# Wide-form projection step: how the high-part and low-part activation products are issued into one PSUM bank

A Trainium2 kernel in Tile, reviewed for correctness before it was run.

## The reference

~~~python
import jax, jax.numpy as jnp
from jax import lax
import numpy as np
D_MODEL = 2048
BATCH = 1
SEQ = 256
DEPTH = 2
N_EVEN = (DEPTH + 1) // 2
N_ODD = DEPTH // 2
GLA_HEADS = 4
GLA_DK = 128
GLA_DV = 256
GLA_GATE_RANK = 16
GLA_TAU = 16.0
GLA_CHUNK = 64
DIL_PAIRS = ((128, 1), (512, 4), (2048, 16))
DIL_GROUPS = len(DIL_PAIRS)
DIL_HEADS = 4
DIL_HEAD_DIM = 128
DIL_BLOCK = 128
MLSTM_HEADS = 4
MLSTM_DQK = 128
MLSTM_DV = 256
MLSTM_CONV = 4
MLSTM_CHUNK = 64
MLA_HEADS = 8
MLA_Q_RANK = 512
MLA_KV_RANK = 512
MLA_NOPE = 128
MLA_ROPE = 64
MLA_DV = 128
ROPE_THETA = 10000.0
ATTN_BLOCK = 128
FFN_HIDDEN = -((-8 * D_MODEL) // (3 * 256)) * 256
DEEPNORM_ALPHA = (2.0 * DEPTH) ** 0.25
DEEPNORM_BETA = (8.0 * DEPTH) ** -0.25
GLA_QK_W = GLA_HEADS * GLA_DK
GLA_V_W = GLA_HEADS * GLA_DV
DIL_W = DIL_GROUPS * DIL_HEADS * DIL_HEAD_DIM
EVEN_SPLITS = (GLA_QK_W, GLA_QK_W, GLA_V_W, GLA_GATE_RANK, GLA_V_W, DIL_W, DIL_W, DIL_W)
EVEN_IN = sum(EVEN_SPLITS)
EVEN_OUT = GLA_V_W + DIL_HEADS * DIL_HEAD_DIM
MQK_W = MLSTM_HEADS * MLSTM_DQK
MV_W = MLSTM_HEADS * MLSTM_DV
ODD_SPLITS = (MQK_W, MQK_W, MV_W, MLSTM_HEADS, MLSTM_HEADS, MV_W, MLA_Q_RANK, MLA_KV_RANK, MLA_ROPE)
ODD_IN = sum(ODD_SPLITS)
ODD_OUT = MV_W + MLA_HEADS * MLA_DV
kernel_name = 'hybrid_gla_dilated_mlstm_mla_deepnorm'
F32 = jnp.float32
def _split(y, sizes):
    return jnp.split(y, np.cumsum(sizes)[:-1].tolist(), axis=-1)
def layer_norm(x, g, b, eps=1e-5):
    xf = x.astype(F32)
    mu = jnp.mean(xf, -1, keepdims=True)
    var = jnp.mean(jnp.square(xf - mu), -1, keepdims=True)
    return ((xf - mu) * lax.rsqrt(var + eps) * g.astype(F32) + b.astype(F32)).astype(x.dtype)
def head_layer_norm(x, g, eps=1e-5):
    xf = x.astype(F32)
    mu = jnp.mean(xf, -1, keepdims=True)
    var = jnp.mean(jnp.square(xf - mu), -1, keepdims=True)
    return (xf - mu) * lax.rsqrt(var + eps) * g.astype(F32)
def rms_norm(x, g, eps=1e-6):
    xf = x.astype(F32)
    return (xf * lax.rsqrt(jnp.mean(xf * xf, -1, keepdims=True) + eps) * g.astype(F32)).astype(x.dtype)
def swiglu(x, w_gu, w_d):
    gate, up = jnp.split(x @ w_gu, 2, axis=-1)
    return (jax.nn.silu(gate) * up) @ w_d
def gla(q, k, v, g1, w_g2, b_g):
    B_, S_, H, dk = q.shape
    dv = v.shape[-1]
    L = GLA_CHUNK
    N = S_ // L
    log_a = jax.nn.log_sigmoid((g1 @ w_g2 + b_g).astype(F32)) / GLA_TAU
    log_a = log_a.reshape(B_, N, L, H, dk)
    q = (q.astype(F32) * dk ** -0.5).reshape(B_, N, L, H, dk)
    k = k.astype(F32).reshape(B_, N, L, H, dk)
    v = v.astype(F32).reshape(B_, N, L, H, dv)
    b = jnp.cumsum(log_a, axis=2)
    b_last = b[:, :, -1]
    q_dec = q * jnp.exp(b)
    k_inv = k * jnp.exp(-b)
    k_end = k * jnp.exp(b_last[:, :, None] - b)
    tril = jnp.tril(jnp.ones((L, L), dtype=bool))
    scores = jnp.where(tril, jnp.einsum('bnihd,bnjhd->bnhij', q_dec, k_inv), 0.0)
    o_intra = jnp.einsum('bnhij,bnjhe->bnihe', scores, v)
    s_loc = jnp.einsum('bnjhd,bnjhe->bnhde', k_end, v)
    def step(state, inp):
        decay, s_c = inp
        return state * decay[..., None] + s_c, state
    init = jnp.zeros((B_, H, dk, dv), F32)
    _, s_prev = lax.scan(step, init, (jnp.moveaxis(jnp.exp(b_last), 1, 0), jnp.moveaxis(s_loc, 1, 0)))
    s_prev = jnp.moveaxis(s_prev, 0, 1)
    o_inter = jnp.einsum('bnihd,bnhde->bnihe', q_dec, s_prev)
    return (o_intra + o_inter).reshape(B_, S_, H, dv)
def dilated_branch(q, k, v, window, dilation):
    B_, S_, H, Dh = q.shape
    span = window // dilation
    blk = DIL_BLOCK
    unit = dilation * blk
    S_pad = -((-S_) // unit) * unit
    nb = S_pad // unit
    def regroup(t):
        t = jnp.pad(t, ((0, 0), (0, S_pad - S_), (0, 0), (0, 0)))
        t = jnp.moveaxis(t.reshape(B_, S_pad // dilation, dilation, H, Dh), 2, 1)
        return t.reshape(B_, dilation, nb, blk, H, Dh)
    def with_prev(t):
        prev = jnp.pad(t, ((0, 0), (0, 0), (1, 0), (0, 0), (0, 0), (0, 0)))[:, :, :-1]
        return jnp.concatenate([prev, t], axis=3)
    qg = regroup(q)
    kb = with_prev(regroup(k))
    vb = with_prev(regroup(v))
    s = jnp.einsum('bdnihe,bdnjhe->bdnhij', qg, kb).astype(F32) * Dh ** -0.5
    qi = jnp.arange(blk)[:, None] + blk
    kj = jnp.arange(2 * blk)[None, :]
    rel = qi - kj
    band = (rel >= 0) & (rel <= span)
    no_prev = (jnp.arange(nb) == 0)[:, None, None] & (kj < blk)[None]
    valid = band[None] & ~no_prev
    s = jnp.where(valid[:, None], s, -jnp.inf)
    m = jnp.max(s, -1, keepdims=True)
    p = jnp.exp(s - m)
    den = jnp.sum(p, -1, keepdims=True)
    o = jnp.einsum('bdnhij,bdnjhe->bdnihe', p / den, vb.astype(F32))
    lse = jnp.swapaxes((m + jnp.log(den))[..., 0], 3, 4)
    def ungroup(t):
        t = t.reshape((B_, dilation, S_pad // dilation) + t.shape[4:])
        t = jnp.moveaxis(t, 1, 2)
        return t.reshape((B_, S_pad) + t.shape[3:])[:, :S_]
    return ungroup(o), ungroup(lse)
def causal_conv(u, w, b):
    C = u.shape[-1]
    K = w.shape[0]
    out = lax.conv_general_dilated(u, w[:, None, :].astype(u.dtype), window_strides=(1,),
                                   padding=[(K - 1, 0)], dimension_numbers=('NWC', 'WIO', 'NWC'),
                                   feature_group_count=C)
    return out + b
def mlstm(q, k, v, i_pre, f_pre):
    B_, S_, H, dk = q.shape
    dv = v.shape[-1]
    L = MLSTM_CHUNK
    N = S_ // L
    q = q.astype(F32).reshape(B_, N, L, H, dk)
    k = (k.astype(F32) * dk ** -0.5).reshape(B_, N, L, H, dk)
    v = v.astype(F32).reshape(B_, N, L, H, dv)
    log_f = jax.nn.log_sigmoid(f_pre.astype(F32)).reshape(B_, N, L, H)
    log_i = i_pre.astype(F32).reshape(B_, N, L, H)
    b = jnp.cumsum(log_f, axis=2)
    b_last = b[:, :, -1]
    a = b_last[:, :, None] - b + log_i
    m_loc = jnp.max(a, axis=2)
    w = jnp.exp(a - m_loc[:, :, None])
    c_loc = jnp.einsum('bnjh,bnjhd,bnjhe->bnhde', w, k, v)
    n_loc = jnp.einsum('bnjh,bnjhd->bnhd', w, k)
    def step(carry, inp):
        c, n, m = carry
        g, cl, nl, ml = inp
        m_new = jnp.maximum(g + m, ml)
        s_old = jnp.exp(g + m - m_new)
        s_new = jnp.exp(ml - m_new)
        c_new = c * s_old[..., None, None] + cl * s_new[..., None, None]
        n_new = n * s_old[..., None] + nl * s_new[..., None]
        return (c_new, n_new, m_new), (c, n, m)
    init = (jnp.zeros((B_, H, dk, dv), F32), jnp.zeros((B_, H, dk), F32), jnp.zeros((B_, H), F32))
    xs = (jnp.moveaxis(b_last, 1, 0), jnp.moveaxis(c_loc, 1, 0), jnp.moveaxis(n_loc, 1, 0), jnp.moveaxis(m_loc, 1, 0))
    _, (c_prev, n_prev, m_prev) = lax.scan(step, init, xs)
    c_prev = jnp.moveaxis(c_prev, 0, 1)
    n_prev = jnp.moveaxis(n_prev, 0, 1)
    m_prev = jnp.moveaxis(m_prev, 0, 1)
    inter_log = b + m_prev[:, :, None, :]
    d_log = b[:, :, :, None, :] - b[:, :, None, :, :] + log_i[:, :, None, :, :]
    tril = jnp.tril(jnp.ones((L, L), dtype=bool))
    d_log = jnp.where(tril[:, :, None], d_log, -jnp.inf)
    m_t = jnp.maximum(inter_log, jnp.max(d_log, axis=3))
    dmat = jnp.exp(d_log - m_t[:, :, :, None, :])
    qk = jnp.einsum('bnihd,bnjhd->bnijh', q, k) * dmat
    inter_scale = jnp.exp(inter_log - m_t)
    num = (jnp.einsum('bnijh,bnjhe->bnihe', qk, v)
           + inter_scale[..., None] * jnp.einsum('bnihd,bnhde->bnihe', q, c_prev))
    nq = jnp.sum(qk, axis=3) + inter_scale * jnp.einsum('bnihd,bnhd->bnih', q, n_prev)
    den = jnp.maximum(jnp.abs(nq), jnp.exp(-m_t))
    return (num / den[..., None]).reshape(B_, S_, H, dv)
def rope(x, cos, sin):
    half = x.shape[-1] // 2
    x1, x2 = x[..., :half], x[..., half:]
    return jnp.concatenate([x1 * cos - x2 * sin, x1 * sin + x2 * cos], axis=-1)
def causal_latent_attention(q_nope, q_rope, k_nope, k_rope, v):
    B_, S_, H, _ = q_nope.shape
    nb = S_ // ATTN_BLOCK
    scale = (MLA_NOPE + MLA_ROPE) ** -0.5
    k_pos = jnp.arange(S_)
    def blocks(t):
        return jnp.moveaxis(t.reshape((B_, nb, ATTN_BLOCK) + t.shape[2:]), 1, 0)
    def one_block(args):
        qn, qr, i = args
        s = (jnp.einsum('bihd,bjhd->bhij', qn, k_nope)
             + jnp.einsum('bihr,bjr->bhij', qr, k_rope)).astype(F32) * scale
        q_pos = i * ATTN_BLOCK + jnp.arange(ATTN_BLOCK)
        s = jnp.where(k_pos[None, :] <= q_pos[:, None], s, -jnp.inf)
        p = jax.nn.softmax(s, axis=-1)
        return jnp.einsum('bhij,bjhe->bihe', p.astype(v.dtype), v)
    o = lax.map(one_block, (blocks(q_nope), blocks(q_rope), jnp.arange(nb)))
    return jnp.moveaxis(o, 0, 1).reshape(B_, S_, H, v.shape[-1])
def mixer_even(x, w_in, gla_wg2, gla_bg, gla_norm_g, w_o):
    B_, S_, _ = x.shape
    gq, gk, gv, gg, gr, dq, dk, dv = _split(x @ w_in, EVEN_SPLITS)
    o_a = gla(gq.reshape(B_, S_, GLA_HEADS, GLA_DK), gk.reshape(B_, S_, GLA_HEADS, GLA_DK),
              gv.reshape(B_, S_, GLA_HEADS, GLA_DV), gg, gla_wg2, gla_bg)
    o_a = rms_norm(o_a, gla_norm_g) * jax.nn.silu(gr.reshape(B_, S_, GLA_HEADS, GLA_DV).astype(F32))
    grp = (B_, S_, DIL_GROUPS, DIL_HEADS, DIL_HEAD_DIM)
    dq, dk, dv = dq.reshape(grp), dk.reshape(grp), dv.reshape(grp)
    outs = []
    lses = []
    for g, (window, dilation) in enumerate(DIL_PAIRS):
        o_g, lse_g = dilated_branch(dq[:, :, g], dk[:, :, g], dv[:, :, g], window, dilation)
        outs.append(o_g)
        lses.append(lse_g)
    wts = jax.nn.softmax(jnp.stack(lses, 0), axis=0)
    o_b = jnp.sum(wts[..., None] * jnp.stack(outs, 0), axis=0)
    o = jnp.concatenate([o_a.reshape(B_, S_, -1), o_b.reshape(B_, S_, -1)], axis=-1)
    return o.astype(x.dtype) @ w_o
def mixer_odd(x, cos, sin, w_in, conv_w, conv_b, mlstm_bi, mlstm_bf, mlstm_norm_g,
              mla_qnorm_g, mla_kvnorm_g, mla_wuq, mla_wukv, w_o):
    B_, S_, _ = x.shape
    cq, ck, cv, ci, cf, co, mq, mkv, mkr = _split(x @ w_in, ODD_SPLITS)
    qk = jax.nn.silu(causal_conv(jnp.concatenate([cq, ck], -1), conv_w, conv_b))
    cq, ck = jnp.split(qk, 2, axis=-1)
    h = mlstm(cq.reshape(B_, S_, MLSTM_HEADS, MLSTM_DQK), ck.reshape(B_, S_, MLSTM_HEADS, MLSTM_DQK),
              cv.reshape(B_, S_, MLSTM_HEADS, MLSTM_DV), ci + mlstm_bi, cf + mlstm_bf)
    o_c = jax.nn.sigmoid(co.reshape(B_, S_, MLSTM_HEADS, MLSTM_DV).astype(F32)) * head_layer_norm(h, mlstm_norm_g)
    q = (rms_norm(mq, mla_qnorm_g) @ mla_wuq).reshape(B_, S_, MLA_HEADS, MLA_NOPE + MLA_ROPE)
    q_nope, q_rope = q[..., :MLA_NOPE], q[..., MLA_NOPE:]
    q_rope = rope(q_rope, cos[:, :, None, :], sin[:, :, None, :]).astype(q.dtype)
    kv = (rms_norm(mkv, mla_kvnorm_g) @ mla_wukv).reshape(B_, S_, MLA_HEADS, MLA_NOPE + MLA_DV)
    k_nope, v = kv[..., :MLA_NOPE], kv[..., MLA_NOPE:]
    k_rope = rope(mkr, cos, sin).astype(mkr.dtype)
    o_d = causal_latent_attention(q_nope, q_rope, k_nope, k_rope, v)
    o = jnp.concatenate([o_c.reshape(B_, S_, -1).astype(x.dtype), o_d.reshape(B_, S_, -1).astype(x.dtype)], axis=-1)
    return o @ w_o
def setup_inputs(seed: int = 0) -> dict:
    key = jax.random.key(seed)
    ks = iter(jax.random.split(key, 32))
    def nrm(shape, fan_in, scale=1.0):
        return jax.random.normal(next(ks), shape, F32) * (scale * fan_in ** -0.5)
    def gain(shape):
        return 1.0 + 0.02 * jax.random.normal(next(ks), shape, F32)
    def small(shape, s=0.02):
        return s * jax.random.normal(next(ks), shape, F32)
    ne, no = N_EVEN, N_ODD
    x = jax.random.normal(next(ks), (BATCH, SEQ, D_MODEL), F32)
    positions = (jax.random.randint(next(ks), (BATCH, 1), 0, 1024, dtype=jnp.int32)
                 + jnp.arange(SEQ, dtype=jnp.int32)[None, :])
    return {
        'x': x,
        'positions': positions,
        'even_w_in': nrm((ne, D_MODEL, EVEN_IN), D_MODEL),
        'even_gla_wg2': nrm((ne, GLA_GATE_RANK, GLA_QK_W), GLA_GATE_RANK),
        'even_gla_bg': small((ne, GLA_QK_W), 0.1),
        'even_gla_norm_g': gain((ne, GLA_DV)),
        'even_w_o': nrm((ne, EVEN_OUT, D_MODEL), EVEN_OUT, DEEPNORM_BETA),
        'odd_w_in': nrm((no, D_MODEL, ODD_IN), D_MODEL),
        'odd_conv_w': nrm((no, MLSTM_CONV, 2 * MQK_W), MLSTM_CONV),
        'odd_conv_b': small((no, 2 * MQK_W)),
        'odd_mlstm_bi': small((no, MLSTM_HEADS), 0.1),
        'odd_mlstm_bf': jnp.linspace(3.0, 6.0, MLSTM_HEADS, dtype=F32)[None, :] + small((no, MLSTM_HEADS), 0.01),
        'odd_mlstm_norm_g': gain((no, MLSTM_DV)),
        'odd_mla_qnorm_g': gain((no, MLA_Q_RANK)),
        'odd_mla_kvnorm_g': gain((no, MLA_KV_RANK)),
        'odd_mla_wuq': nrm((no, MLA_Q_RANK, MLA_HEADS * (MLA_NOPE + MLA_ROPE)), MLA_Q_RANK),
        'odd_mla_wukv': nrm((no, MLA_KV_RANK, MLA_HEADS * (MLA_NOPE + MLA_DV)), MLA_KV_RANK),
        'odd_w_o': nrm((no, ODD_OUT, D_MODEL), ODD_OUT, DEEPNORM_BETA),
        'ln1_g': gain((DEPTH, D_MODEL)),
        'ln1_b': small((DEPTH, D_MODEL)),
        'ffn_wgu': nrm((DEPTH, D_MODEL, 2 * FFN_HIDDEN), D_MODEL),
        'ffn_wd': nrm((DEPTH, FFN_HIDDEN, D_MODEL), FFN_HIDDEN, DEEPNORM_BETA),
        'ln2_g': gain((DEPTH, D_MODEL)),
        'ln2_b': small((DEPTH, D_MODEL)),
    }
def reference(x, positions, even_w_in, even_gla_wg2, even_gla_bg, even_gla_norm_g, even_w_o,
              odd_w_in, odd_conv_w, odd_conv_b, odd_mlstm_bi, odd_mlstm_bf, odd_mlstm_norm_g,
              odd_mla_qnorm_g, odd_mla_kvnorm_g, odd_mla_wuq, odd_mla_wukv, odd_w_o,
              ln1_g, ln1_b, ffn_wgu, ffn_wd, ln2_g, ln2_b):
    inv_freq = ROPE_THETA ** (-jnp.arange(0, MLA_ROPE, 2, dtype=F32) / MLA_ROPE)
    angles = positions.astype(F32)[..., None] * inv_freq
    cos, sin = jnp.cos(angles), jnp.sin(angles)
    for l in range(DEPTH):
        j = l // 2
        if l % 2 == 0:
            h = mixer_even(x, even_w_in[j], even_gla_wg2[j], even_gla_bg[j], even_gla_norm_g[j], even_w_o[j])
        else:
            h = mixer_odd(x, cos, sin, odd_w_in[j], odd_conv_w[j], odd_conv_b[j], odd_mlstm_bi[j],
                          odd_mlstm_bf[j], odd_mlstm_norm_g[j], odd_mla_qnorm_g[j], odd_mla_kvnorm_g[j],
                          odd_mla_wuq[j], odd_mla_wukv[j], odd_w_o[j])
        x = layer_norm(DEEPNORM_ALPHA * x + h, ln1_g[l], ln1_b[l])
        x = layer_norm(DEEPNORM_ALPHA * x + swiglu(x, ffn_wgu[l], ffn_wd[l]), ln2_g[l], ln2_b[l])
    return x
_drawn_inputs = setup_inputs
def setup_inputs(seed=0):
    import zlib
    import numpy as np
    out = dict(_drawn_inputs(seed))
    spreads = {}
    factors = {'even_gla_wg2': 3.163,
     'even_gla_bg': 7.48,
     'even_gla_norm_g': 8.0,
     'odd_conv_b': 8.0,
     'odd_mlstm_bi': 64.0,
     'odd_mlstm_norm_g': 53.275,
     'odd_mla_qnorm_g': 8.0,
     'odd_mla_kvnorm_g': 8.0}
    for name, (base, spread) in spreads.items():
        noise = np.random.default_rng([zlib.crc32(name.encode()), seed]).standard_normal(out[name].shape)
        drawn = base * np.exp(spread * noise) if base else spread * noise
        out[name] = __import__('jax').numpy.asarray(drawn.astype(out[name].dtype))
    for name, factor in factors.items():
        out[name] = (out[name] * factor).astype(out[name].dtype)
    return out
~~~

## The kernel before

This version passed the check below.

Parts that the change does not touch are left out, as marked.

~~~python
import math
from contextlib import ExitStack
import numpy as np
import concourse.bass as bass
import concourse.tile as tile
from concourse import mybir
F32 = mybir.dt.float32
F32R = mybir.dt.float32r
I32 = mybir.dt.int32
U32 = mybir.dt.uint32
AF = mybir.ActivationFunctionType
ALU = mybir.AluOpType
AX = mybir.AxisListType
P = 128
TOK = 256
D = 2048
KD = D // P
FFN = 5632
NF = FFN // P
ALPHA = 4.0 ** 0.25
NEG = -3.0e38
UPC = 8
SPLIT_BUFS = 4
THETA = 10000.0
XW = TOK + 64
MOVE = 32
STREAMED = {"e": ((144, 320), (848, 128)), "o": ((144, 64), (224, 32), (464, 192)), "f": (), "g": ()}
# ... lines 28 to 34 left out
UNITS = {
# ... lines 36 to 48 left out
CST, CST_W = _layout([
    ("ident", 128), ("on128", 128), ("on2048", 128), ("first", 4), ("invf", 1),
])
CSE, CSE_W = _layout([("cum", 128), ("keep", 128), ("dil", 1152)])
CSO, CSO_W = _layout([
    ("ones", 128), ("perm", 128), ("dup", 128), ("sel", 512), ("triu", 128), ("caus", 384),
])
PRM, PRM_W = _layout([
# ... lines 57 to 59 left out
PRE, PRE_W = _layout([("wg2", 512), ("gng", 256)])
PRO, PRO_W = _layout([
    ("convw", 32), ("convb", 8), ("bi", 1), ("bf", 1), ("mng", 256), ("qng", 4), ("kvg", 4),
])
def host_consts():
# ... lines 65 to 73 left out
    put(cst, CST, "on2048", 1.0 / 2048)
    put(cst, CST, "first", np.array([1.0 / 2048, 0, 0, 0]))
    same = (i[:, None] // 64) == (i[None, :] // 64)
    tri = i[:, None] <= i[None, :]
# ... lines 78 to 80 left out
    dil = np.full((P, 1152), NEG, np.float32)
    for t in range(2):
        for g, dl in enumerate((1, 4, 16)):
            n = P * (t + 1)
            qi = i[:, None] + P * t
            kj = np.arange(n)[None, :]
            rel = qi - kj
            ok = (rel >= 0) & (rel % dl == 0) & (rel // dl <= 128)
            o = t * 384 + g * n
            dil[:, o:o + n] = np.where(ok, 0.0, NEG)
    put(cse, CSE, "dil", dil)
    put(cso, CSO, "ones", 1.0 / 512)
    perm = np.zeros((P, P))
    for m in range(P):
        s = m if m < 64 else (m - 32 if m < 96 else m - 96)
        if m >= 64:
            s = (m - 64 + 32) if m < 96 else (m - 96)
        perm[64 + s, m] = 1.0
    put(cso, CSO, "perm", perm)
    dup = np.zeros((P, P))
    for m in range(P):
        dup[m % 64, m] = 1.0
        dup[64 + m % 64, m] = 1.0
    put(cso, CSO, "dup", dup)
    sel = np.zeros((P, 4, P))
    for h in range(4):
        sel[h, h, :] = 1.0
    put(cso, CSO, "sel", sel.reshape(P, 512))
    put(cso, CSO, "triu", np.where(tri, 0.0, NEG))
    put(cso, CSO, "caus", np.concatenate([np.zeros((P, P))] + 2 * [np.where(i[None, :] <= i[:, None], 0.0, NEG)], 1))
    invf = (np.float32(THETA) ** (-np.arange(0, 64, 2, dtype=np.float32) / np.float32(64))).astype(np.float32)
    put(cst, CST, "invf", np.tile(invf, 4)[:, None])
    return cst, cse, cso
class Stream:
    def __init__(self, K, wdram):
        self.K, self.wdram = K, wdram
        self.plan = []
        self.parts = {}
        self.loaded = 0
        self.hold = None
        self.moving = set()
    def hold_after(self, *ins):
        self.hold = (-(-len(self.plan) // UPC) + SPLIT_BUFS - 2,) + ins
    def load(self):
        K = self.K
        nc = K.nc
        c = self.loaded
        self.loaded += 1
        raw = K.wraw.tile([P, UPC * P], F32, tag="raw", name=f"wr{c}")
        at = MOVE if c in self.moving else 0
        hi = K.whi.tile([P, UPC * P + 2 * MOVE], F32R, tag="hi", name=f"wh{c}")[:, at:at + UPC * P]
        lo = K.wlo.tile([P, UPC * P + 2 * MOVE], F32R, tag="lo", name=f"wl{c}")[:, at:at + UPC * P]
        with ExitStack() as late:
            if self.hold is not None and c >= self.hold[0]:
                for i in self.hold[1:]:
                    late.enter_context(K.tc.issue_after(i.ins))
                self.hold = None
            step = UPC * P // (4 if c == 0 else 1)
            for a in range(0, UPC * P, step):
                s = slice(a, a + step)
                if c == 0 and a in (0, UPC * P - step) and K.even_first:
                    K.load_x(int(a > 0), 1, nc.sync)
                nc.sync.dma_start(raw[:, s], self.wdram[c][:, s])
                nc.scalar.activation(hi[:, s], raw[:, s], AF.Copy)
                nc.vector.tensor_tensor(lo[:, s], raw[:, s], hi[:, s].bitcast(F32), ALU.subtract)
        self.parts[c] = (hi, lo)
    def ahead(self, units):
        while self.loaded * UPC < len(self.plan) + units and self.loaded < self.wdram.shape[0]:
            self.load()
    def mark(self, first, count):
        assert first % UPC == 0 and count % UPC == 0
        self.moving.update(range(first // UPC, (first + count) // UPC))
    def take(self, units, moving=False):
        n = len(units)
        c, o = divmod(len(self.plan), UPC)
        assert o + n <= UPC and moving == (c in self.moving)
        self.ahead(n)
        if o == 0:
            self.parts.pop(c - 1, None)
        self.plan += units
        hi, lo = self.parts[c]
        return hi[:, o * P:(o + n) * P], lo[:, o * P:(o + n) * P]
class Kern:
    def __init__(self, ctx, tc, aps, phases):
        self.ctx, self.tc, self.nc = ctx, tc, tc.nc
        self.aps = aps
        self.phases = phases
        nc = self.nc
        en = ctx.enter_context
        self.cpool = en(tc.tile_pool(name="cpool", bufs=1))
        self.wraw = en(tc.tile_pool(name="wraw", bufs=4))
        self.whi = en(tc.tile_pool(name="whi", bufs=SPLIT_BUFS))
        self.wlo = en(tc.tile_pool(name="wlo", bufs=SPLIT_BUFS))
        self.lnp = en(tc.tile_pool(name="lnp", bufs=1))
        self.tmp = en(tc.tile_pool(name="tmp", bufs=6))
        self.gap = self.lnp.tile([P, 48], F32, name="gap")
        self.pl = en(tc.tile_pool(name="pl", bufs=1, space=bass.MemoryType.PSUM))
        self.pp = en(tc.tile_pool(name="pp", bufs=4, space=bass.MemoryType.PSUM))
        self.pa = en(tc.tile_pool(name="pa", bufs=3, space=bass.MemoryType.PSUM))
        self.st = Stream(self, aps["wst"])
        o = 0
        for p in phases:
            for a, n in STREAMED[p]:
                self.st.mark(o + a, n)
            o += UNITS[p]
        self.fresh, self.steps = True, 0
        self.n = 0
        self.cpool.tile([P, 16], F32, name="gap0")
        self.X = self.cpool.tile([P, KD, 2, XW], F32R, name="X")
        self.y = self.cpool.tile([P, KD, TOK], F32, name="y")
        self.T = self.cpool.tile([P, TOK], F32, name="ropeT")
        self.misc = self.cpool.tile([P, 8], F32, name="misc")
        nc.gpsimd.memset(self.misc[:, 0:1], 1.0)
        nc.gpsimd.memset(self.misc[:, 1:2], 1e-5)
        nc.gpsimd.memset(self.misc[:, 2:3], 1e-6)
        nc.gpsimd.memset(self.misc[:, 3:4], float(np.pi / 2))
        self.even_first = "e" in phases
        self.one = self.misc[:, 0:1]
        z = self.lnp.tile([P, TOK], F32, tag="s1", name="z")
        nc.vector.memset(z, 0.0)
        zr = self.lnp.tile([P, TOK], F32R, tag="s2", name="zr")
        nc.vector.tensor_copy(zr, z)
        ps = self.pl.tile([P, 512], F32, tag="pl", name="plz")
        for _ in range(14):
            nc.tensor.matmul(ps[:, :TOK], zr[:, :P], zr, start=True, stop=True)
        self.warm(AF.Exp)
        self.e5 = self.misc[:, 1:2]
        self.e6 = self.misc[:, 2:3]
    def load_x(self, n0, w, queue):
        x = self.y[:, n0:n0 + w, :]
        queue.dma_start(x, self.aps["xT"][:, n0:n0 + w, :])
        for n in range(n0, n0 + w):
            i = self.split(self.X, n, self.y[:, n, :])
        return i
    def load_consts(self):
        self.cst = self.load(self.cpool, "cst", CST_W)
        self.prm = self.load(self.cpool, "prm", PRM_W)
        self.ident = self.cc(self.cst, CST, "ident")
        self.on128 = self.cc(self.cst, CST, "on128")
        self.on2048 = self.cc(self.cst, CST, "on2048")
    def warm(self, func, after=None):
        if after is None:
            self.nc.scalar.preload_act_table(func)
        else:
            with self.tc.issue_after(after.ins):
                self.nc.scalar.preload_act_table(func)
    def load(self, pool, name, w):
        t = pool.tile([P, w], F32, name=name + "_sb")
        self.nc.scalar.dma_start(t, self.aps[name])
        return t
    @staticmethod
    def cc(t, lay, n):
        o, w = lay[n]
        return t[:, o:o + w]
    def nm(self, s):
        self.n += 1
        return f"{s}_{self.n}"
    def proj_ps(self):
        return self.pp.tile([P, 512], F32, tag="pp", name=self.nm("pp"))
    def att_ps(self):
        self.fresh, self.steps = True, 0
        return self.pa.tile([P, 512], F32, tag="pa", name=self.nm("pa"))
    def t1k(self, w=TOK):
        return self.tmp.tile([P, TOK + 2], F32, tag="t1k", name=self.nm("t1k"))[:, :w]
    @staticmethod
    def hi(X, n):
        return X[:, n, 0, :TOK]
    @staticmethod
    def lo(X, n):
        return X[:, n, 1, :TOK]
    def split(self, X, n, src):
        nc = self.nc
        i = nc.scalar.activation(self.hi(X, n), src, AF.Copy)
        nc.vector.tensor_tensor(self.lo(X, n), src, self.hi(X, n).bitcast(F32), ALU.subtract)
        return i
    def bgroup(self, X, specs, K, korder=None, form="wide", pre=None, pa=(), skew=1, tail=4, done=None):
        ks = list(korder) if korder is not None else list(range(K))
        nb = len(specs)
        pss = [self.att_ps() if b in pa else self.proj_ps() for b in range(nb)]
        cut = K - tail if nb > 1 else 0
        seq = [(b, i) for b in range(nb) for i in range(min(skew, cut))]
        seq += [(b, i) for i in range(skew, cut) for b in range(nb)]
        seq += [(b, i) for b in range(nb) for i in range(cut, K)]
        for b, i in seq:
            if pre is not None and b == 0:
                pre(i)
            self.fresh |= b == 0 and nb > 1 and i in (0, cut)
            self.bstep(pss[b], X, specs[b].unit(ks[i]), ks[i], i == 0, i == K - 1, form)
            if done is not None and i == K - 1:
                done(b, pss[b])
        return pss
    def bblk(self, X, spec, K, **kw):
        return self.bgroup(X, [spec], K, **kw)[0]
    def bstep(self, ps, X, unit, k, first, last, form):
        nc = self.nc
        wh, wl = self.st.take([unit])
        n = TOK + 2 if form == "raw" else TOK
        xh, xl = X[:, k, 0, :n], X[:, k, 1, :n]
        if form == "wide":
            p, c = ps[:, :TOK], ps[:, TOK:]
            if not last:
                nc.tensor.matmul(p, wh, xh, start=first, stop=False)
            for s in self.cuts(TOK):
                nc.tensor.matmul(c[:, s], wh, xl[:, s], start=False, stop=False, skip_group_check=True)
            nc.tensor.matmul(c, wl, xh, start=False, stop=False, skip_group_check=True)
            if last:
                nc.tensor.matmul(p, wh, xh, start=first, stop=True)
        else:
            p = ps[:, :n]
            nc.tensor.matmul(p, wh, xh, start=first, stop=False)
            if form == "raw":
                nc.tensor.matmul(p, wh, xl, start=False, stop=False)
            else:
                for s in self.cuts(TOK):
                    nc.tensor.matmul(p[:, s], wh, xl[:, s], start=False, stop=False, skip_group_check=True)
            nc.tensor.matmul(p, wl, xh, start=False, stop=last)
    def cuts(self, n):
        self.steps = self.steps + 1 if self.fresh else 0
        if self.steps < 4:
            return slice(0, n),
        self.fresh, self.steps = False, 0
        return slice(0, P), slice(P, n)
    def bout(self, out, ps):
        nc = self.nc
        t = self.t1k()
        nc.scalar.activation(t, ps[:, TOK:], AF.Copy)
        nc.vector.tensor_tensor(out, ps[:, :TOK], t, ALU.add)
    def ablk(self, X, specs, K):
        nc = self.nc
        self.fresh, self.steps = True, 0
        pss = [self.proj_ps() for _ in range(2)]
        for k in range(K):
            wh, wl = self.st.take([w.unit(k) for w in specs], moving=True)
            for t in range(2):
                xh, xl = (X[:, k, a, t * P:(t + 1) * P] for a in range(2))
                for c in (0, TOK) if k < K - 1 else (TOK, 0):
                    s = slice(c, c + TOK)
                    go = lambda a, w, first=False, last=False: nc.tensor.matmul(
                        pss[t][:, s], a, w[:, s], start=first and c == 0, stop=last and c == 0, skip_group_check=c > 0)
                    go(xh, wh, first=(k == 0))
                    if k > 0 and self.fresh and c > 0:
                        self.fresh = False
                        for d in (c, c + P):
                            nc.tensor.matmul(pss[t][:, d:d + P], xh, wl[:, d:d + P], start=False, stop=False,
                                             skip_group_check=True)
                    else:
                        go(xh, wl)
                    go(xl, wh, last=(k == K - 1))
        self.fresh, self.steps = True, 0
        return pss
    def res_ln_begin(self, g, b, last):
        nc = self.nc
        self.gc, self.bc = self.cc(self.prm, PRM, g), self.cc(self.prm, PRM, b)
        self.last = last
        if not last:
            for i, (p, sign) in enumerate(((self.gc, 1.0), (self.bc, -1.0))):
                h, l = (self.X[:, :, a, TOK + i] for a in range(2))
                nc.scalar.activation(h, p, AF.Copy, scale=sign)
                nc.vector.scalar_tensor_tensor(l, p, sign, h.bitcast(F32), ALU.mult, ALU.subtract)
        self.s1 = self.lnp.tile([P, TOK], F32, tag="s1", name=self.nm("s1"))
        self.s2 = self.lnp.tile([P, TOK], F32, tag="s2", name=self.nm("s2"))
        self.cb = self.lnp.tile([P, TOK], F32, tag="cb", name=self.nm("cb"))
    def raw_x(self, n):
        if not self.last:
            nc = self.nc
            y, g = self.y[:, n, :], self.gc[:, n:n + 1]
            nc.scalar.activation(self.hi(self.X, n), y, AF.Copy, scale=g)
            nc.vector.scalar_tensor_tensor(self.lo(self.X, n), y, g, self.hi(self.X, n).bitcast(F32),
                                           ALU.mult, ALU.subtract)
    def ln_acc(self, n):
        nc = self.nc
        y = self.y[:, n, :]
        if n == 0:
            nc.vector.tensor_copy(self.s1, y)
            nc.scalar.activation(self.s2, y, AF.Square)
        else:
            t = self.t1k()
            nc.scalar.activation(t, y, AF.Square)
            nc.vector.tensor_tensor(self.s1, self.s1, y, ALU.add)
            nc.vector.tensor_tensor(self.s2, self.s2, t, ALU.add)
    def res_blk(self, n, ps, narrow, x=None):
        nc = self.nc
        y = self.y[:, n, :]
        base = ps[:, :TOK] if n == 0 else self.cb
        op = ALU.add if n == 0 else ALU.subtract
        if x is not None:
            nc.vector.scalar_tensor_tensor(y, x, ALPHA, base, ALU.mult, op)
        else:
            xh, xl = self.hi(self.X, n).bitcast(F32), self.lo(self.X, n).bitcast(F32)
            nc.vector.scalar_tensor_tensor(y, xh, ALPHA, base, ALU.mult, op)
            nc.vector.scalar_tensor_tensor(y, xl, ALPHA, y, ALU.mult, ALU.add)
        if n > 0:
            nc.vector.tensor_tensor(y, y, ps[:, :TOK], ALU.add)
        if not narrow:
            nc.vector.tensor_tensor(y, y, ps[:, TOK:], ALU.add)
        if n > 0:
            self.res_end(n)
    def res_first(self):
        nc = self.nc
        y = self.y[:, 0, :]
        p = self.att_ps()
        nc.tensor.matmul(p[:, :TOK], self.on128, y, start=True, stop=True)
        nc.scalar.activation(self.cb, p[:, :TOK], AF.Copy)
        nc.vector.tensor_tensor(y, y, self.cb, ALU.subtract)
        self.res_end(0)
    def res_end(self, n):
        if n < KD - 1:
            self.ln_acc(n)
        self.raw_x(n)
    def stat(self, col, src, first=False):
        nc = self.nc
        for t in range(2):
            w = self.lps[:, 0:4] if first and t == 0 else self.lps[:, col + t:col + t + 1]
            r = self.cc(self.cst, CST, "first") if first and t == 0 else self.on2048[:, 0:1]
            i = nc.tensor.matmul(w, src[:, t * P:(t + 1) * P], r, start=first and t == 0, stop=True,
                                 skip_group_check=not (first and t == 0))
        return i
    def ln_stats(self, early=False):
        nc = self.nc
        p = self.lps = self.att_ps()
        yl = self.y[:, KD - 1, :]
        sq = self.t1k()
        nc.scalar.activation(sq, yl, AF.Square)
        st = self.tmp.tile([P, 8], F32, tag="lst", name=self.nm("lst"), bufs=2)
        pb = self.pl.tile([P, 512], F32, tag="pl", name=self.nm("pl"))
        self.mu, self.rs = (self.att_ps() if early else pb)[:, :TOK], pb[:, TOK:]
        def diag(col):
            dg = self.t1k()
            for t in range(2):
                nc.vector.tensor_scalar(dg[:, t * P:(t + 1) * P], self.ident, st[:, col + t:col + t + 1], float(D),
                                        ALU.mult, ALU.mult)
            return dg
        self.stat(0, self.s1, first=True)
        self.stat(2, self.s2)
        self.stat(0, yl)
        nc.vector.tensor_copy(st[:, 0:2], p[:, 0:2])
        dm = diag(0)
        if early:
            nc.tensor.matmul(self.mu, self.on2048, dm, start=True, stop=True)
        yield
        self.stat(2, sq)
        nc.vector.tensor_tensor(st[:, 4:6], st[:, 0:2], st[:, 0:2], ALU.mult)
        nc.vector.tensor_tensor(st[:, 4:6], p[:, 2:4], st[:, 4:6], ALU.subtract)
        nc.scalar.activation(st[:, 6:8], st[:, 4:6], AF.Sqrt, bias=self.e5)
        yield
        nc.vector.reciprocal(st[:, 2:4], st[:, 6:8])
        dr = diag(2)
        if not early:
            yield
            nc.tensor.matmul(self.mu, self.on2048, dm, start=True, stop=True)
            yield
        nc.tensor.matmul(self.rs, self.on2048, dr, start=True, stop=True)
    def center(self, n0, w):
        y = self.y[:, n0:n0 + w, :]
        self.nc.vector.tensor_tensor(y, y, self.mu.unsqueeze(1).to_broadcast([P, w, TOK]), ALU.subtract)
    def scale(self, n0, w):
        y = self.y[:, n0:n0 + w, :]
        self.nc.vector.tensor_tensor(y, y, self.rs.unsqueeze(1).to_broadcast([P, w, TOK]), ALU.mult)
    def affine(self, n):
        y = self.y[:, n, :]
        self.nc.scalar.activation(y, y, AF.Identity, scale=self.gc[:, n:n + 1], bias=self.bc[:, n:n + 1])
    def ln_last(self):
        widths = (2, 2, 4, 3, 2, 1, 1, 1)
        starts = [sum(widths[:i]) for i in range(len(widths))]
        todo = list(zip(starts, widths))
        for i, _ in enumerate(self.ln_stats(early=True)):
            if i == 1:
                self.center(*todo[0])
        self.center(*todo[1])
        for i, (n0, w) in enumerate(todo):
            self.scale(n0, w)
            if i + 2 < len(todo):
                self.center(*todo[i + 2])
            for n in range(n0, n0 + w):
                self.affine(n)
            ns = slice(n0, n0 + w)
            self.nc.sync.dma_start(self.aps["out"][:, ns, :], self.y[:, ns, :])
    def normed(self, n0, w=2):
        self.center(n0, w)
        self.scale(n0, w)
        for n in range(n0, n0 + w):
            self.affine(n)
        self.split(self.X, slice(n0, n0 + w), self.y[:, n0:n0 + w, :])
    def ln_groups(self, first, second):
        steps = self.ln_stats()
        self.applied = 0
        def pre(i):
            if i in (3, 4, 5, 6, 7):
                next(steps, None)
            if i > 8 and i % 2:
                self.normed(self.applied)
                self.applied += 2
        p1 = self.bgroup(self.X, first, KD, form="raw", pre=pre, skew=2)
        outs = yield p1
        a0 = self.applied
        def pre(i):
            if self.applied < KD and i % 2 == 0:
                self.normed(self.applied)
                self.applied += 2
        yield self.bgroup(self.X, second, KD, pre=pre, pa=(0, 1, 2))
    def bout_raw(self, out, ps):
        nc = self.nc
        a = self.t1k(w=TOK + 2)
        nc.scalar.activation(a, ps[:, :TOK + 2], AF.Copy, scale=-1.0)
# ... lines 485 to 487 left out
    def ffn(self, l, last):
        nc, tc = self.nc, self.tc
        with tc.tile_pool(name=f"hp{l}", bufs=1) as hp:
            H = hp.tile([P, NF, 2, TOK], F32R, name=f"h{l}")
# ... lines 492 to 512 left out
            for j in range(5, NF):
                si = out(j, *[self.bblk(self.X, w, KD) for w in specs((j,))], False)
                if l == 0 and j == NF // 2:
                    self.rope()
            self.warm(AF.Sqrt, si)
            self.res_ln_begin(f"ln2g{l}", f"ln2b{l}", last)
            self.fresh, self.steps = True, 0
            for n in range(KD):
# ... lines 521 to 524 left out
                self.res_blk(n, ps, end, x=self.y[:, n, :])
            if last:
                self.ln_last()
    def oproj(self, O, name, ks, l, kept):
        K = len(ks)
        self.res_ln_begin(f"ln1g{l}", f"ln1b{l}", False)
        def done(n, ps):
            if n == 1:
# ... lines 533 to 537 left out
    def rope(self):
# ... lines 539 to 544 left out
        MAG = 1.5 * 2.0 ** 23
# ... lines 546 to 572 left out
    def softmax_rows(self, sm, w, scale, pool):
        nc = self.nc
        mx = pool.tile([P, 3], F32, tag="smx", name=self.nm("mx"), bufs=4)
# ... lines 576 to 587 left out
    def even(self):
        nc, tc = self.nc, self.tc
        with ExitStack() as so:
            op = so.enter_context(tc.tile_pool(name="evo", bufs=1))
            O = op.tile([P, 12, 2, TOK], F32R, name="oE")
# ... lines 593 to 595 left out
    def even_body(self, s, O):
            nc, tc = self.nc, self.tc
            mp = s.enter_context(tc.tile_pool(name="ev", bufs=1))
            m2 = s.enter_context(tc.tile_pool(name="ev2", bufs=2))
            X = self.X
            sTs = []
            for i in range(2):
                z = mp.tile([P, 3, P], F32, name=f"sT{i}")
                nc.vector.memset(z, 0.0)
                sTs.append(z)
            E = lambda c: w128("even_w_in", c)
            gq = mp.tile([P, 4, TOK], F32, name="gq")
            gk = mp.tile([P, 4, TOK], F32, name="gk")
            g1 = mp.tile([P, TOK], F32, name="g1")
            first = [W("even_w_in", (2048, 16, 0)), E(512), E(0), E(640), E(128), E(768)]
            def get_x(i):
                if i > 0 and i % 2 == 0:
                    self.x_split = self.load_x(i, 2, nc.sync)
            pss = self.bgroup(X, first, KD, pre=get_x, pa=(4, 5))
            with tc.issue_after(self.x_split.ins):
                self.load_consts()
# ... lines 617 to 629 left out
            la = mp.tile([P, 2, 512], F32, name="la")
            pzs, es = [], []
            for t in range(2):
                pz = self.att_ps()
                nc.tensor.matmul(pz, g1[:64, t * P:(t + 1) * P], wg2[:64, :], start=True, stop=True)
                e = m2.tile([P, 768], F32, tag="sm", name=self.nm("lz"))[:, :512]
# ... lines 636 to 645 left out
            v = mp.tile([P, 2, 4, TOK], F32, name="gv")
            rst = mp.tile([P, 16], F32, name="rst")
            dv = self.y[:, :12, :].rearrange("p (t g a) c -> p t g (a c)", t=2, g=3)
            def gla_decay(h):
# ... lines 650 to 653 left out
                pt = m2.tile([P, 9, P], F32, tag="PT", name=self.nm("gd"))
# ... lines 655 to 657 left out
                bl = m2.tile([P, 4], F32, tag="bl", name=self.nm("bl"))
# ... lines 659 to 684 left out
            def gla_out(h):
                sT = sTs[h % 2]
                po = [self.att_ps()[:, :TOK] for _ in range(2)]
                nc.tensor.matmul(po[0], sT[:, 0, :], v[:, 0, h, :], start=True, stop=True)
                nc.tensor.matmul(po[1], sT[:, 1, :], v[:, 0, h, :], start=True, stop=False)
                nc.tensor.matmul(po[1], sT[:, 2, :], v[:, 1, h, :], start=False, stop=True)
                for t in range(2):
                    ov = v[:, t, h, :]
# ... lines 693 to 715 left out
            def dil_proj(h):
                q = m2.tile([P, 3, TOK], F32, tag="dq", name=self.nm("dq"))
                kk = m2.tile([P, 3, TOK], F32, tag="dk", name=self.nm("dk"))
# ... lines 719 to 722 left out
            def dil_softmax(h, q, kk):
                sms = []
                for t in range(2):
                    n = P * (t + 1)
                    sm = m2.tile([P, 768], F32, tag="sm", name=self.nm("sm"))
                    for gs in ((0, 1, 2),) if t == 0 else ((0, 1), (2,)):
                        ps = self.proj_ps()
                        self.fresh, self.steps = True, 0
                        for i, g in enumerate(gs):
                            nc.tensor.matmul(ps[:, i * n:(i + 1) * n], q[:, g, t * P:(t + 1) * P], kk[:, g, :n],
                                             start=True, stop=True)
                        w, c = len(gs) * n, gs[0] * n
                        o = t * 384 + c
                        nc.vector.tensor_tensor(sm[:, c:c + w], ps[:, :w], dil[:, o:o + w], ALU.add)
# ... lines 737 to 739 left out
            def dil_turn(h, sms):
                PT = m2.tile([P, 9, P], F32, tag="PT", name=self.nm("PT"))
# ... lines 742 to 761 left out
            for h in range(4):
                if h < 3:
                    nqk = dil_proj(h + 1)
                else:
                    gr0 = self.ablk(X, [E(2064 + P * j) for j in range(4)], KD)
                turned = dil_turn(*soft) if soft is not None else None
                soft = dil_softmax(h, *qk)
                if turned is not None:
                    dil_out(*turned)
                qk = nqk
# ... lines 772 to 777 left out
            for g, pss in enumerate((gr0, gr1)):
                for t in range(2):
                    gr = m2.tile([P, 3, TOK], F32, tag="dq", name=self.nm("gr"))[:, :2, :]
# ... lines 781 to 791 left out
    def odd(self):
        nc, tc = self.nc, self.tc
        with ExitStack() as so:
            op = so.enter_context(tc.tile_pool(name="odo", bufs=1))
            O = op.tile([P, 16, 2, TOK], F32R, name="oO")
# ... lines 797 to 799 left out
    def odd_body(self, s, O):
            nc, tc = self.nc, self.tc
            mp = s.enter_context(tc.tile_pool(name="od", bufs=1))
            m2 = s.enter_context(tc.tile_pool(name="od2", bufs=2))
            mp.tile([P, 8], F32, name="gap2")
            cso = self.load(mp, "cso", CSO_W)
            pro = self.load(mp, "pro", PRO_W)
            C = lambda n: self.cc(cso, CSO, n)
            R = lambda n: self.cc(pro, PRO, n)
            X = self.X
            E = lambda c: w128("odd_w_in", c)
            spec = mp.tile([P, TOK], F32, name="spec")
            qk = mp.tile([P, 8, TOK], F32, name="qk")
            first = [W("odd_w_in", (2048, 4, 0), (2052, 4, 32), (4104, 64, 64))]
            groups = self.ln_groups([E(3592 + P * n) for n in range(4)], first + [E(3080 + P * n) for n in range(4)])
            for n, ps in enumerate(next(groups)):
                o = qk[:, n, :]
# ... lines 817 to 824 left out
            def rms_feat(name, g, raw):
                hl = mp.tile([P, 4, 2, TOK], F32R, name=name + "HL")
# ... lines 827 to 845 left out
            row = lambda n, w=TOK: mp.tile([4, w], F32, name="row_" + n)
# ... lines 847 to 860 left out
            RB = mp.tile([4, TOK], F32, name="RB")
# ... lines 862 to 874 left out
            av = mp.tile([P, 2, 8, P], F32, name="av")
# ... lines 876 to 881 left out
            mv = mp.tile([P, 8, 10], F32, name="mv")
            def mlstm_scores(h):
# ... lines 884 to 886 left out
                dm = m2.tile([P, 3, P], F32, tag=("kn", "qn")[h % 2], name=self.nm("dm"))
# ... lines 888 to 897 left out
            def mlstm_out(h, dm):
                po = [self.att_ps()[:, :257] for _ in range(2)]
                nc.tensor.matmul(po[0], dm[:, 0, :], v[:, 0, h, 0:257], start=True, stop=True)
                nc.tensor.matmul(po[1], dm[:, 1, :], v[:, 0, h, 0:257], start=True, stop=False)
                nc.tensor.matmul(po[1], dm[:, 2, :], v[:, 1, h, 0:257], start=False, stop=True)
                for t in range(2):
                    mm = mv[:, 2 * h + t, :]
# ... lines 905 to 913 left out
            def mla_proj(h):
                kn, qn = (m2.tile([P, 384], F32, tag=n, name=self.nm(n))[:, :TOK] for n in ("kn", "qn"))
                qr = m2.tile([P, TOK], F32, tag="qr", name=self.nm("qr"))
# ... lines 917 to 922 left out
            def mla_softmax(h, kn, qn, qr):
                ps = self.att_ps()
                for t, o in ((1, 0), (0, TOK)):
                    p = ps[:, o:o + P * (t + 1)]
                    nc.tensor.matmul(p, qn[:, t * P:(t + 1) * P], kn[:, :P * (t + 1)], start=True, stop=False)
                    nc.tensor.matmul(p, qr[:, t * P:(t + 1) * P], kr[:, :P * (t + 1)], start=False, stop=True)
                sm = m2.tile([P, 384], F32, tag="sm", name=self.nm("sm"))
                nc.vector.tensor_tensor(sm, ps[:, :384], caus, ALU.add)
# ... lines 931 to 933 left out
            def mla_turn(h, sm):
                pt = self.att_ps()
                PT = m2.tile([P, 384], F32, tag="PT", name=self.nm("PT"))
# ... lines 937 to 940 left out
            def mla_out(h, PT):
                po = self.att_ps()
                nc.tensor.matmul(po[:, P:TOK], av[:, 0, h, :], PT[:, :P], start=True, stop=False)
                nc.tensor.matmul(po[:, P:TOK], av[:, 1, h, :], PT[:, P:TOK], start=False, stop=True)
                nc.tensor.matmul(po[:, :P], av[:, 0, h, :], PT[:, TOK:], start=True, stop=True)
                self.split(O, 8 + h, po[:, :TOK])
            cols = mp.tile([P, 2, 8], F32, name="cols")
# ... lines 948 to 963 left out
            for h in range(8):
                nkq = None
                if h < 7:
                    conv(h + 1)
                    nkq = mla_proj(h + 1)
                turned = mla_turn(*soft) if soft is not None else None
                soft = mla_softmax(h, *kq)
                if turned is not None:
                    mla_out(*turned)
                kq = nkq
# ... lines 974 to 1003 left out
    def run(self):
# ... lines 1005 to 1012 left out
        if "f" in ph:
            self.ffn(0, last=False)
        if "o" in ph:
            self.odd()
        if "g" in ph:
            self.ffn(1, last=True)
        else:
            with self.tc.tile_pool(name="dbg", bufs=1) as dp:
                for n in range(KD):
                    t = dp.tile([P, TOK], F32, name=f"d{n}")
                    nc.vector.tensor_tensor(t, self.hi(self.X, n).bitcast(F32), self.lo(self.X, n).bitcast(F32), ALU.add)
                    nc.sync.dma_start(self.aps["out"][:, n, :], t)
        assert len(self.st.plan) == n_units(ph), (len(self.st.plan), n_units(ph))
def host_arrays(inputs, plan):
    g = {k: np.asarray(v) for k, v in inputs.items()}
# ... lines 1028 to 1034 left out
    }
    nch = -(-len(plan) // UPC)
    wst = np.zeros((nch, P, UPC * P), f32)
    for i, (name, k, segs) in enumerate(plan):
# ... lines 1039 to 1068 left out
SHAPES = {
# ... lines 1070 to 1072 left out
def build(nc, phases="efog"):
    aps = {n: nc.dram_tensor(n, sh, F32, kind="ExternalInput").ap() for n, sh in SHAPES.items()}
    aps["pos"] = nc.dram_tensor("pos", (P, TOK), I32, kind="ExternalInput").ap()
    nch = -(-n_units(phases) // UPC)
    aps["wst"] = nc.dram_tensor("wst", (nch, P, UPC * P), F32, kind="ExternalInput").ap()
    aps["out"] = nc.dram_tensor("out", (P, KD, TOK), F32, kind="ExternalOutput").ap()
# ... lines 1079 to 1083 left out
def kernel(**inputs):
    import concourse.bacc as _bacc
    from concourse.bass_utils import run_bass_kernel_spmd as _run
    nc = _bacc.Bacc("TRN2", target_bir_lowering=False, num_devices=1)
    plan = build(nc)
    r = _run(nc, [host_arrays(inputs, plan)], core_ids=[0])
# ... lines 1090 to 1092 left out
~~~

## The change

In the wide form, one PSUM bank holds the main product in columns 0 to 255 and the correction terms in columns 256 to 511. On the occasional step where `cuts` used to split the correction matmul in two, the new code issues one 512-column matmul. It multiplies `wh` by the high and low halves of X together and so fills both halves of the bank with one instruction. Every other step keeps the separate 256-column matmuls, and the last step of a block is never merged.

~~~diff
--- before.py
+++ after.py
@@ -277,12 +277,16 @@
         n = TOK + 2 if form == "raw" else TOK
         xh, xl = X[:, k, 0, :n], X[:, k, 1, :n]
         if form == "wide":
             p, c = ps[:, :TOK], ps[:, TOK:]
-            if not last:
-                nc.tensor.matmul(p, wh, xh, start=first, stop=False)
-            for s in self.cuts(TOK):
-                nc.tensor.matmul(c[:, s], wh, xl[:, s], start=False, stop=False, skip_group_check=True)
+            both = len(self.cuts(TOK)) > 1 and not last
+            if both:
+                nc.tensor.matmul(ps.rearrange("p (a b) -> p a b", a=2), wh, X[:, k, :, :TOK], start=first,
+                                 stop=False, skip_group_check=not first)
+            else:
+                if not last:
+                    nc.tensor.matmul(p, wh, xh, start=first, stop=False)
+                nc.tensor.matmul(c, wh, xl, start=False, stop=False, skip_group_check=True)
             nc.tensor.matmul(c, wl, xh, start=False, stop=False, skip_group_check=True)
             if last:
                 nc.tensor.matmul(p, wh, xh, start=first, stop=True)
         else:
~~~

## The check

The check is the build for the chip, then a run in the instruction-level simulator with its race detector on. The run must end, and the outputs must be finite and agree with the reference within bounds. The ways it can end:

A. it passes
B. a data race: two accesses to the same memory (SBUF, PSUM or DRAM) that nothing orders, a PSUM bank conflict among them
C. a semaphore race: a wait that different increments can meet, or an increment or clear that is not ordered with a wait and can change what the wait sees
D. deadlock or hang: instructions wait on each other for ever, whether the build finds the cycle, the simulator stops, or the run times out
E. NaN or inf turns up in an output or on the way
F. wrong values: finite, but they differ from the reference by more than the check allows
G. a read of memory that was never written or still holds another tile's data, or an access out of bounds
H. the build refuses the kernel: no space, an operand or instruction that the hardware rules do not allow, or a check of the builder such as low-precision accumulation
I. the chip stops the program with an error

## The review, before the run

**When the merged path runs.** `cuts` returns a tuple, so `len(self.cuts(TOK)) > 1` is legal. It is still called exactly once per wide step, so `fresh` and `steps` advance as before. In the first even `bgroup` (six specs, `skew=1`), the two `att_ps` calls leave `fresh=True, steps=0`. Steps (0,0), (1,0), (2,0) give 1, 2, 3, and (3,0) gives 4. So block 3 takes the merged path with `first=True`. Elsewhere it can fall in mid-block with `first=False`. When the fourth step is also `last`, `both` is False, the correction runs as one 256-column matmul, and `p` still gets its closing matmul.

**Shapes and layout.** `ps` is a full `[P, 512]` tile from `proj_ps` or `att_ps`. The rearrange gives `[P, 2, 256]`: a=0 is `p`, a=1 is `c`. `X[:, k, :, :TOK]` is also `[P, 2, 256]`, high half first. The row step is 320 elements for X (`XW`) and 256 for `O` and `H`. Columns 256 and 257, which hold the raw-form extras, are not read. The halves therefore pair correctly: `wh·xh` goes to `p` and `wh·xl` to `c`.

**Size.** 512 fp32 columns are 2048 bytes, exactly one bank, and 512 is the moving limit. The `pz` matmul already uses a 512-column fp32 moving operand.

**Written bits, first step.** The Trainium skill's PSUM page says that a starting matmul clears the bits of the whole bank and overwrites its output. The merged instruction clears 512 columns and writes all of them. The following `nc.tensor.matmul(c, wl, xh, start=False, ...)` adds to `c`. Before, `p` cleared the bank, `c` was overwritten by `wh·xl`, then added to. The sums are the same.

**Written bits, later steps.** Both halves were written on step 0, so the merged matmul with `start=False` accumulates in both. No term is lost or doubled: each step still contributes `wh·xh`, `wh·xl` and `wl·xh` once. The merged branch excludes `last`, so the late `p` matmul is not duplicated.

**Ordering and races.** The merged matmul needs both the ScalarE write of `hi` and the VectorE write of `lo`; Tile sees both through the access pattern. The old code needed `lo` in the next PE instruction anyway, so no new wait cycle appears. No writer of `lo` depends on the `p` product. Consumers such as `bout` still follow the last `p` matmul in the same bank. Tile also serialises two engines' accesses to the same bank within one tile.

**Slots and unwritten data.** No tile is added, so pool counts and slot order are unchanged. `pre` still runs before block 0's step, so `hi` and `lo` of that k are written before any block reads them.

**Dtypes and numerics.** X and the weights stay F32R and the output stays fp32. The accumulation order in each half is unchanged: `c` still receives `wh·xl` before `wl·xh`.

**Least trusted place.** This is the accumulation-group check on the `first` merged step: `start=first, stop=False, skip_group_check=not first`. It opens a checked group over columns 0 to 511. Later checked matmuls touch only `p` (0 to 255), and the only `stop=True` is on `p`.

If the checker tracks groups by bank, or accepts a sub-range, nothing is wrong. If it demands an identical region, block 3 step 1 is refused. If it tracks elements and `stop=True` closes only those it covers, `c` stays open when `ps[:, TOK:]` is read. The narrow form puts `skip_group_check=True` on partial ranges, so the shown code gives no precedent for an unskipped sub-range. On the arithmetic and on the hardware bits the sequence is right, and the open group belongs to the same bank that the final `p` matmul closes. For `first=False` the check is skipped, so that case is safe.

A smaller doubt is a builder rule on F32R operands with two free dimensions. The output is contiguous and the inner count is 256, so no shown rule is broken.

A 0.70, B 0.02, C 0.01, D 0.02, E 0.02, F 0.05, G 0.06, H 0.10, I 0.02

Forecast: A.

## The result

The version passed the check. It also gave the right result on a Trainium2 chip.

## Why

The change alters how two products are issued, not what is summed.

**Each product once per step.** On a merged step one matmul adds `wh·xh` into columns 0 to 255 and `wh·xl` into 256 to 511, and `nc.tensor.matmul(c, wl, xh, ...)` then adds the third term. On every other step the first two are issued separately, with `wh·xh` left to the closing matmul on the last step. Within each column half the order of additions is as before, so merging adds no rounding difference by itself. The old step with two cuts only divided `c` into disjoint column ranges, so making it one matmul changes no sum either.

**The guard `and not last`.** This is a place where a small slip would give wrong sums, and the case does occur. In the first even group K is 16, `tail` is 4 and `cut` is 12. At (0,12) the line `self.fresh |= b == 0 and nb > 1 and i in (0, cut)` sets `fresh` again. Steps (0,12), (0,13) and (0,14) count 1, 2 and 3, and (0,15) counts 4. That fourth step is the last step of block 0.

Without the guard, the merged matmul would add `wh·xh` to `p`, and `if last:` would add it a second time. The values would be finite and wrong (not run). With the guard, the `else` branch leaves `p` to the closing matmul.

**A merged first step.** In the same group (0,0), (1,0), (2,0) and (3,0) count 1 to 4, so block 3 starts its bank with the merged matmul. It carries `start=True`, clears the bank's bits and writes all 512 columns. The next matmul into `c` has `start=False` and adds to `wh·xl`. The Trainium skill's page "PSUM — Partial Sum Buffer" gives this rule: a starting matmul clears the written bits of the whole bank on the quadrants it writes.

Had a second starting matmul on `c` followed, it would have cleared the bits of `p`, and the next addition to `p` would have overwritten it (not run).

**A merged later step.** With `start=first` false, both halves already hold data from step 0 with their bits set, so the matmul accumulates in both.

**Layout.** `ps.rearrange("p (a b) -> p a b", a=2)` keeps columns 0 to 255 as a=0. X holds its high half at index 0 of the third dimension. `:TOK` stops before columns 256 and 257, where `res_ln_begin` puts the gain and bias columns. Without `:TOK` the X operand would be 2 by 320, which neither matches the output nor fits 512 columns. The pattern "(b a)" would have interleaved the halves and given wrong values (not run).

**Ordering.** The merged matmul reads `hi`, written by ScalarE, and `lo`, written by VectorE. Tile derives both waits from the operand. The old code needed `lo` one matmul later, so the wait moves earlier but has no new source. The bank is read only after the closing `p` matmul, and no pool or tile changed.

**The group check.** The merged first step is checked over 512 columns, while the only `stop=True` covers columns 0 to 255. The build and the simulator accepted this. Nothing shown says which rule the checker uses, by bank, by address or otherwise.

Also not settled is which blocks reach a merged step with `first=False`, because many callers are left out, and whether the change saves time.

## On a chip

The simulator follows the written bits of PSUM, but the Trainium skill's page "PSUM — Partial Sum Buffer" says that the chip does not guard accumulation rules and gives wrong numbers without an error, and that its bits persist from earlier kernels. Here the bank of each wide-form block begins with a starting matmul and the version also gave the right result on a Trainium2 chip, which settles that point for the run made. Nothing shown gives a chip timing.

## The review in hindsight

The forecast was right. Two steps decided it: "The merged matmul needs both the ScalarE write of `hi` and the VectorE write of `lo`", which left no new dependency to fear, and the written-bits argument that the starting merged matmul "clears 512 columns and writes all of them", so that the next matmul on `c` adds rather than overwrites.

The review picked the group check as the least trusted place and left it as a probability. That was fair: the code shown from before the change has no checked matmul on part of an open checked range, and only the check settled that it is accepted.

One count was left undone. "When the fourth step is also `last`, `both` is False" is stated as a possibility. Counting (0,12) to (0,15) in the first even group shows that it happens there. That makes `and not last` a guard the kernel needs, not a precaution. The statement that the merged path "can fall in mid-block with `first=False`" was also given without a trip. The conclusion was not affected.

## What to carry to other kernels

When matmuls into the two halves of a PSUM bank are merged, list each product per step and check that every one is issued exactly once, above all on the first and last steps, where special branches sit. Count a shared step counter through the real issue order to see which block and step take the new path. Check that a starting matmul is the first write of its bank and that no later one starts again while a sum in that bank is still being accumulated, because it clears the written bits of the whole 2 KiB bank on the quadrants it writes.
